# A change to a kernel

A Trainium2 kernel in Tile. Each change is traced through the code before it is run; then its result is given, and at the end why.

## The inputs

From the reference program:

~~~python
D_MODEL = 1024
BATCH = 1
SEQ = 256
DEPTH = 2
HEAD_DIM = 64
BRANCH_WIDTH = D_MODEL
N_BRANCH = 3
SSM_INNER = BRANCH_WIDTH
SSM_HEAD_DIM = 64
SSM_HEADS = SSM_INNER // SSM_HEAD_DIM
SSM_GROUPS = 4
SSM_HEADS_PER_GROUP = SSM_HEADS // SSM_GROUPS
SSM_STATE = 128
SSM_CONV_DIM = SSM_INNER + 2 * SSM_GROUPS * SSM_STATE
CONV_WIDTH = 4
SSD_CHUNK = 128
SWA_HEADS = BRANCH_WIDTH // HEAD_DIM
SWA_KV_HEADS = 4
SWA_GROUP = SWA_HEADS // SWA_KV_HEADS
SWA_WINDOW = 128
SWA_BLOCK = 128
FOX_HEADS = BRANCH_WIDTH // HEAD_DIM
FOX_BLOCK = 128
ROPE_THETA = 10000.0
NORM_EPS = 1e-6
IN_SIZES = (SSM_CONV_DIM, SSM_INNER, SSM_HEADS,
            SWA_HEADS * HEAD_DIM, SWA_KV_HEADS * HEAD_DIM, SWA_KV_HEADS * HEAD_DIM, BRANCH_WIDTH,
            FOX_HEADS * HEAD_DIM, FOX_HEADS * HEAD_DIM, FOX_HEADS * HEAD_DIM, FOX_HEADS, BRANCH_WIDTH,
            N_BRANCH * D_MODEL)
N_IN = sum(IN_SIZES)
DEPTH_2 = 1
MEM_LEN = 256
SSM_WIDTH = 512
SSM_GROUP = 16
SSM_STATE_2 = 64
def setup_inputs(seed=0):
    out = dict(first_inputs(seed))
    for name, value in second_inputs(seed + 1).items():
        if name != "x":
            out[name + "_2"] = value
    return out
def setup_inputs(seed=0):
    import zlib
    import numpy as np
    out = dict(_drawn_inputs(seed))
    spreads = {}
    factors = {'sinks': 3.731,
     'g_mem_2': 8.0,
     'lam_re_2': 64.0,
     'log_dt_2': 173.504,
     'c_im_2': 28.816,
     'g_q_2': 26.126,
     'g_k_2': 35.378,
     'g_qm_2': 6.594,
     'g_km_2': 7.961,
     'b_group_2': 52.976,
     'b_expert_2': 36.951,
     'lam_im_2': 8.0,
     'b_re_2': 8.0,
     'b_im_2': 8.0,
     'c_re_2': 8.0,
     'w_glu_2': 4.385,
     'g_ffn_2': 6.909}
    for name, (base, spread) in spreads.items():
        noise = np.random.default_rng([zlib.crc32(name.encode()), seed]).standard_normal(out[name].shape)
        drawn = base * np.exp(spread * noise) if base else spread * noise
        out[name] = __import__('jax').numpy.asarray(drawn.astype(out[name].dtype))
    for name, factor in factors.items():
        out[name] = (out[name] * factor).astype(out[name].dtype)
    return out
~~~

## The kernel

This version passes the check below. Parts that the changes do not touch are left out, as marked.

~~~python
import math
from contextlib import ExitStack, contextmanager
import numpy as np
import concourse.bass as bass
import concourse.tile as tile
from concourse import mybir
from concourse._compat import with_exitstack
import concourse._compat as _compat
def _warn_once_fixed(msg, *args, **kwargs):
    kwargs.pop("level", None)
_compat.warn_once_per_call_stack = _warn_once_fixed
_compat.log.warn_once_per_call_stack = _warn_once_fixed
# ... lines 13 to 25 left out
RAWX, RAWE = 4, 2
# ... lines 27 to 36 left out
for _n, _s in (("xbc", 2048), ("az", 1024), ("dt", 16), ("bq", 1024), ("bk", 256), ("bv", 256),
               ("bz", 1024), ("cq", 1024), ("ck", 1024), ("cv", 1024), ("cf", 16), ("cz", 1024),
# ... lines 39 to 41 left out
def host_consts():
# ... lines 43 to 56 left out
    inv = np.float32(10000.0) ** (-np.arange(0, 64, 2, dtype=np.float32) / np.float32(64))
    ang = (pos[:, None] * inv[None, :]).astype(np.float32)
    c["rope"] = np.stack([np.cos(ang), np.sin(ang)]).astype(np.float32)
    inv2 = (1.0 / (np.float32(10000.0) ** (np.arange(0, 64, 2, dtype=np.float32) / np.float32(64)))).astype(np.float32)
    c["inv"] = inv2[None, :]
# ... lines 62 to 74 left out
    OFF2[_n] = _o
    _o += _s
# ... lines 77 to 93 stand in the diff
"""
TWO_PI = 6.283185
def bcast_rows(ap, n, p=128):
    return bass.AP(tensor=ap.tensor, offset=ap.offset, ap=[[0, p], [1, n]])
@with_exitstack
def tile_model(ctx: ExitStack, tc: tile.TileContext, I: dict, out: bass.AP):
    nc = tc.nc
    V, S, G, T = nc.vector, nc.scalar, nc.gpsimd, nc.tensor
    const = ctx.enter_context(tc.tile_pool(name="const", bufs=1))
# ... lines 103 to 109 stand in the diff
    lay = phase.enter_context(ExitStack())
    lc = lay.enter_context(tc.tile_pool(name="lc", bufs=1))
    common = {"th", "P", "PT", "cva", "cvt", "rstd", "rstd3", "ss", "nm", "es", "lsum"}
    def wtile(shape, dt, name, bufs=2):
        return (scope[0] if name in common else scope[-1]).tile(shape, dt, name=name, bufs=bufs)
    @contextmanager
    def scoped(name):
        with tc.tile_pool(name=name, bufs=2) as p:
            scope.append(p)
            yield
            scope.pop()
    def mm(o, l, r, start, stop):
        T.matmul(o, l, r, start=start, stop=stop)
# ... lines 123 to 125 left out
    with tc.high_priority(100000):
        nc.sync.dma_start(x[:, 0], I["x"][0, 0:128, :])
        nc.sync.dma_start(row0, bcast_rows(I["norm_w"][0], 1024))
# ... lines 129 to 139 left out
    def late_consts():
        S.copy(ident_r, ident)
# ... lines 142 to 144 left out
        masks = wtile([128, 3, 128], F32, name="th")
        nc.sync.dma_start(masks, I["c_masks"].rearrange("m p n -> p m n"))
        S.copy(mask_r[:, 0, :], masks[:, 0, :])
        S.copy(mask_r[:, 1, :], masks[:, 1, :])
# ... lines 149 to 159 left out
    wcount, scount, share, knob = [0], [0], [SH1], [0]
# ... lines 161 to 173 left out
    def wsplit(raw, n):
        scount[0] += 1
        hi, lo = (f() for f in halves[scount[0] % len(halves)])
# ... lines 177 to 180 left out
    def packed(ps, raw, xT):
        hi, lo = (w.rearrange("p a (b n) -> p (a b) n", b=4) for w in wsplit(raw, 512))
# ... lines 183 to 187 left out
    def proj_tok(xT, src, c0, n, evict, KT=8):
        hv = wload(src, c0, n, KT)
        ps = [psum.tile([128, 512], F32, name="proj", bufs=3) for _ in range(2)]
        for i, (hi, lo) in enumerate(hv):
# ... lines 192 to 202 left out
    def proj_fm(xT, src, c0, n, evict, KT=8):
        for b0 in range(0, n // 128, 2):
            ps = [psum.tile([128, 512], F32, name="proj", bufs=3) for _ in range(2)]
            for k0 in range(0, KT, 4):
                hi, lo = (w.rearrange("p a (b n) -> p (a b) n", n=256)
                          for w in wpiece4(src, k0, c0 + b0 * 128))
                xh, xl = xT[k0 // 4]
                for b in range(2):
                    cs = slice(b * 128, b * 128 + 128)
# ... lines 212 to 223 left out
    def proj_plain(xf, src, c0, n, evict, KT=8):
        ps = [psum.tile([128, 512], F32, name="proj", bufs=3) for _ in range(2)]
        for k0 in range(0, KT, 2):
# ... lines 227 to 237 left out
    def unit(claim=False, dt=F32):
        u = act.tile([128, 1024], dt, name="u", bufs=16)
        if claim:
            G.memset(u[:, 0:1].bitcast(F32), 0.0)
        return u
    def merged_tiles():
        return [unit(), unit()]
    def tsplit(src, t, half, scale=1.0, whole=None):
        hi, lo = half
        tt = slice(t * 128, t * 128 + 128)
        ps = psum.tile([128, 4, 128], F32, name="tp", bufs=2)
# ... lines 249 to 262 left out
        S.activation(dst, xt, AF.Square, accum_out=ss)
        r = rstd_of(ss, 1, 1024)
        V.scalar_tensor_tensor(dst, xt, r[:, 0:1], w_ap, op0=OP.mult, op1=OP.mult)
    def load_row(ap, n, name="rowb", bufs=1):
        w = (const.tile if name == "rowb" else wtile)([128, n], F32, name=name, bufs=bufs)
        nc.sync.dma_start(w, bcast_rows(ap, n))
        return w
# ... lines 270 to 279 left out
    def mul_silu2(dst, ps):
        th = wtile([128, 512], F32, name="th")
        S.activation(th, ps, AF.Tanh, scale=0.5)
        V.scalar_tensor_tensor(th, th, 1.0, ps, op0=OP.add, op1=OP.mult)
        V.tensor_mul(dst, dst, th)
    def run_steps(order, steps, usual):
        for step in order.split():
            step, _, k = step.partition("/")
# ... lines 288 to 293 left out
        nh = len(heads)
# ... lines 295 to 314 left out
        tp = psum.tile([128, 4, 128], F32, name="tp", bufs=2)
# ... lines 316 to 327 left out
    def layer(l):
        W = I["w_in"][l]
        if l == 0:
            with tc.high_priority(100000):
                xT = normT(x, None, row0)
            late_consts()
        else:
            xT = normT(x, I["norm_w"][l])
        Rs = RT = negA = cw = None
        def a_steps():
# ... lines 338 to 343 left out
            rows = ((0, "dt", "dt_bias"), (16, "dt", "dt_bias"), (32, "cf", "f_bias"), (64, "dt", "dt_bias"),
# ... lines 345 to 379 left out
            tp = psum.tile([128, 4, 128], F32, name="tp", bufs=2)
# ... lines 381 to 386 left out
        def a_conv():
            nonlocal cw
            cw = wtile([128, 5, 16], F32, name="cw", bufs=1)
            cr = wtile([128, 128], F32, name="cwr", bufs=1)
# ... lines 391 to 393 left out
            tp = psum.tile([128, 4, 128], F32, name="tp", bufs=2)
# ... lines 395 to 433 left out
        def ev_xbc(c):
            def f(b, ps):
# ... lines 436 to 441 left out
                th = wtile([128, 256], F32, name="cvt")
# ... lines 443 to 454 left out
                tp = psum.tile([128, 4, 128], F32, name="tp", bufs=2)
# ... lines 456 to 461 left out
        def a_ssd(c, t):
# ... lines 463 to 473 left out
            for h0 in range(8 * c, 8 * c + 8, nh):
# ... lines 475 to 487 left out
                E = G if knob[0] and (h0 // nh) % knob[0] == knob[0] - 1 else V
# ... lines 489 to 500 left out
            sq = wtile([128, 512], F32, name="th")
# ... lines 502 to 518 left out
        def rope(dst, src, t, nh):
# ... lines 520 to 522 left out
            u = wtile([128, 512], F32, name="th")
            uv = u[:, :nh * 32].rearrange("p (h d) -> p h d", h=nh)
            E = G if knob[0] else V
# ... lines 526 to 531 left out
        def b_rope(t):
# ... lines 533 to 540 left out
            qr = unit()
# ... lines 542 to 546 left out
                tp = psum.tile([128, 4, 128], F32, name="tp", bufs=2)
# ... lines 548 to 550 left out
            tp = psum.tile([128, 4, 128], F32, name="tp", bufs=2)
# ... lines 552 to 555 left out
        def b_att(g, t):
# ... lines 557 to 565 left out
            def scores(h, o, first):
                mm(o, qT[g][:, h // 2, t * 128:t * 128 + 128], kT[h % 2][:, 2 * g + h // 4, :nS], first, False)
            for h0 in range(0, 8, nh):
                H = slice(8 * g + h0, 8 * g + h0 + nh)
                attn_heads(list(range(h0, h0 + nh)), scores,
                           lambda h, b: Q["kv"][:, b, 256 + 64 * (2 * g + h // 4):320 + 64 * (2 * g + h // 4)],
# ... lines 572 to 575 left out
        def z(i, c):
            if i not in zp:
                zp[i] = [half_pair(), half_pair()]
                if i == 0:
                    Q["nw"] = load_row(I["ssm_norm_w"][l], 1024)
            y = ybr[i][c]
            proj_tok(xT, W, OFF1["abc"[i] + "z"] + 512 * c, 512, lambda t, ps: mul_silu2(y[:, t], ps))
# ... lines 583 to 586 left out
        def gate(i, c):
            gb = load_row(I["gate_bias"][l, i, 512 * c:512 * c + 512], 512, name="gb", bufs=2)
# ... lines 589 to 592 left out
            proj_tok(xT, W, OFF1["gates"] + 1024 * i + 512 * c, 512, ev_g)
        def pr(i, c):
            if "m" not in Q:
                Q["m"] = merged_tiles()
            cs, gt, first = slice(512 * c, 512 * c + 512), gts[i, c], ("m", c) not in Q
            E = G if knob[0] else V
            Q["m", c] = True
            def ev_p(t, ps):
                m = Q["m"][t][:, cs]
                if first:
                    V.scalar_tensor_tensor(m, gt[:, t], 1.0, ps, op0=OP.add, op1=OP.mult)
                else:
                    V.scalar_tensor_tensor(gt[:, t], gt[:, t], 1.0, ps, op0=OP.add, op1=OP.mult)
# ... lines 606 to 612 stand in the diff
        for t in range(2):
            for c in range(2):
                tsplit(merged[t][:, 512 * c:512 * c + 512], t, pair[c], scale=0.5)
        return pair
    def layer_out(l, pair):
        for c in range(2):
            cs = slice(512 * c, 512 * c + 512)
# ... lines 620 to 632 stand in the diff
        V.tensor_scalar(nn, nn, -MAGIC, None, op0=OP.add)
        c1 = 6.28125
        c2 = float(np.float32(round((2 * math.pi - c1) * 2 ** 21) / 2 ** 21))
        c3 = 2 * math.pi - c1 - c2
# ... lines 637 to 658 stand in the diff
        V.tensor_scalar(ph, p, MAGIC, -MAGIC, op0=OP.add, op1=OP.add)
        V.tensor_sub(p, p, ph)
# ... lines 661 to 667 stand in the diff
        w = unit()
        n = w[:, 0:512]
        av, bv = arg[:, 0:512], w[:, 512:1024]
        full = [128, 2, 16, 16]
        tb = tsm[:, :, None, :].to_broadcast(full)
        def times(dst, src):
            V.tensor_tensor(dst.rearrange("p (k j t) -> p k j t", k=2, j=16), tb,
                            src[:, None, :, None].to_broadcast(full), op=OP.mult)
# ... lines 676 to 679 left out
        times(bv, pl)
        V.tensor_add(av, av, bv)
# ... lines 682 to 697 stand in the diff
        V.scalar_tensor_tensor(dst, t1, -0.693359375, dst, op0=OP.mult, op1=OP.add)
        V.scalar_tensor_tensor(dst, t1, 2.12194440e-4, dst, op0=OP.mult, op1=OP.add)
        V.tensor_scalar(t1, t1, -127.0, 127.0, op0=OP.max, op1=OP.min)
        V.tensor_scalar(t3, t1, 127.0, 8388608.0, op0=OP.add, op1=OP.mult)
        V.tensor_scalar(t2, dst, 1.0 / 5040, None, op0=OP.mult)
        for k in (720, 120, 24, 6, 2, 1):
# ... lines 704 to 718 stand in the diff
        V.reciprocal(dt, dt)
        V.tensor_mul(t1, n_re, lam[:, 0])
        V.tensor_mul(t2, n_im, lam[:, 1])
        V.tensor_add(t1, t1, t2)
        V.tensor_mul(f[:, 0], t1, dt)
        V.tensor_mul(t1, n_im, lam[:, 0])
        V.tensor_mul(t2, n_re, lam[:, 1])
# ... lines 726 to 754 stand in the diff
            bbf = self.bb.rearrange("p i c n -> p (i c n)")
            for a in range(2):
                ps_ = slice(64 * a, 64 * a + 64)
                for c, op in ((0, OP.subtract), (1, OP.add)):
                    base = bbf[ps_, 128 * c + 16 * a:128 * c + 16 * a + 16]
# ... lines 760 to 773 stand in the diff
            for c in range(2):
                T.transpose(tp[:, c, :], z[:, c].rearrange("p a d -> p (a d)"), ident)
# ... lines 776 to 787 stand in the diff
                               ap=[list(base.ap[0]), [stride, 2], [0, 16], [1, 16]])
            tu = unit()
            tw, tx = tu[:, 0:512], tu[:, 512:1024]
            v4 = lambda t: t.rearrange("p (c a b) -> p c a b", c=2, a=16)
            ca, sa = (cs[:, k + 256 + 16 * j:k + 272 + 16 * j][:, None, :, None].to_broadcast(full)
                      for k in (256, 848))
# ... lines 794 to 799 stand in the diff
            for c in range(2):
                mm(bu[:, 256 * c:256 * c + 256], self.bT[q][:, 2 * i + c, :], self.u[:, q, :], True, True)
            w, h = unit(), unit()
            A, B = w[:, 0:512], w[:, 512:1024]
            v2 = lambda t: t.rearrange("p (c s) -> p c s", c=2)
            hr, hi, m = h[:, 0:256], h[:, 256:512], h[:, 512:1024]
            V.tensor_tensor(v2(A), v2(bu), ct, op=OP.mult)
            V.tensor_tensor(v2(B), v2(bu), st, op=OP.mult)
            F.tensor_add(hr, A[:, 0:256], B[:, 256:512])
            F.tensor_sub(hi, A[:, 256:512], B[:, 0:256])
            rb = self.r[:, j:j + 1].to_broadcast([128, 256])
            V.tensor_tensor_scan(m[:, 0:256], rb, hr, 0.0, op0=OP.mult, op1=OP.add)
            V.tensor_tensor_scan(m[:, 256:512], rb, hi, 0.0, op0=OP.mult, op1=OP.add)
            V.tensor_tensor(v2(A), v2(m), ct, op=OP.mult)
            V.tensor_tensor(v2(B), v2(m), st, op=OP.mult)
            o = self.h[q][i // 2][:, 512 * (i % 2):512 * (i % 2) + 512]
            E.tensor_sub(o[:, 0:256], A[:, 0:256], B[:, 256:512])
            E.tensor_add(o[:, 256:512], B[:, 0:256], A[:, 256:512])
        def end(self, q):
# ... lines 819 to 826 stand in the diff
            V.tensor_mul(t, y, y)
            V.tensor_scalar(t, t, 0.044715, 1.0, op0=OP.mult, op1=OP.add)
# ... lines 829 to 831 left out
        def glu(self):
            out_ = unit().rearrange("p (q s) -> p q s", q=4)
            raw = [raw_piece(I["w_glu_2"][0], 0, 512, k0) for k0 in (0, 2)]
            for b0 in (0, 2):
                ps = [psum.tile([128, 512], F32, name="proj", bufs=3) for _ in range(2)]
                for b in range(2):
                    cs = slice(128 * (b0 + b), 128 * (b0 + b) + 128)
                    for K in range(4):
                        mm(ps[b][:, :256], raw[K // 2][:, K % 2, cs], self.u[:, K, :], K == 0, K == 3)
                for b in range(2):
                    th = wtile([128, 256], F32, name="cva")
                    S.activation(th, ps[b][:, :256], AF.Tanh, scale=0.25)
                    V.scalar_tensor_tensor(out_[:, b0 + b, :], th, 1.0, self.u[:, b0 + b, :], op0=OP.add, op1=OP.mult)
            return out_
    def rms_heads(src, nh, hd, grow, dst):
        sq = wtile([128, 512], F32, name="th")
# ... lines 848 to 857 left out
        else:
            S.activation(sq[:, :n], src, AF.Square)
            V.tensor_reduce(ss[:, :nh], sq[:, :n].rearrange("p (h d) -> p h d", h=nh), axis=AX.X, op=OP.add)
            rs = rstd_of(ss[:, :nh], nh, hd)
# ... lines 862 to 868 stand in the diff
        V.tensor_mul(dst[:, :, 0:32], x1, c)
        V.tensor_mul(uv, x2, s)
        V.tensor_sub(dst[:, :, 0:32], dst[:, :, 0:32], uv)
        V.tensor_mul(dst[:, :, 32:64], x2, c)
        V.tensor_mul(uv, x1, s)
        V.tensor_add(dst[:, :, 32:64], dst[:, :, 32:64], uv)
    def unit_row(ap):
        w = unit()
        nc.sync.dma_start(w, bcast_rows(ap, 1024))
# ... lines 878 to 890 left out
    def mem_kv(pair):
        kmT = unit().rearrange("p (j s) -> p j s", j=4)
        vm = unit().rearrange("p (t d) -> p t d", t=2)
        gk = load_row(I["g_km_2"][0], 128, name="gkm", bufs=1)
        def ev(t, ps):
            k = wtile([128, 512], F32, name="P")
            rms_heads(ps, 4, 128, gk, k)
            tp = psum.tile([128, 4, 128], F32, name="tp", bufs=2)
            for j in range(4):
                T.transpose(tp[:, j, :], k[:, j * 128:j * 128 + 128], ident)
            S.copy(kmT[:, :, t * 128:t * 128 + 128], tp)
        proj_tok(pair, I["w_mem_kv_2"][0], 0, 512, ev)
        proj_tok(pair, I["w_mem_kv_2"][0], 512, 512, lambda t, ps: S.copy(vm[:, t], ps))
        return kmT, vm
    def final_norm(wb):
        for t in range(2):
            h = unit()
            ss = wtile([128, 1], F32, name="ss")
            S.activation(h, x[:, t], AF.Square, accum_out=ss)
            r = rstd_of(ss, 1, 1024)
# ... lines 911 to 917 stand in the diff
            if pair is not None:
                wf = load_row(I["final_norm_w"], 1024)
# ... lines 920 to 931 stand in the diff
                final_norm(wf)
        def normed():
            nonlocal xT, xf
            xf = [unit().rearrange("p (k s) -> p k s", k=4) for _ in range(2)]
            xT = normT(x, None, wm, xf)
        def memory_kv():
            nonlocal kmT, vm
            kmT, vm = mem_kv(mpair)
        def inputs():
            nonlocal u_fm
            u_fm = unit().rearrange("p (q s) -> p q s", q=4)
            proj_fm(xT, W, OFF2["u"], 512, lambda b, ps: S.copy(u_fm[:, b, :], ps))
            s5.start(u_fm)
        gq = load_row(I["g_q_2"][0], 64, name="gq", bufs=1)
        V.tensor_scalar(gq, gq, 0.125, None, op0=OP.mult)
        gk = load_row(I["g_k_2"][0], 64, name="gk", bufs=1)
        gqm = load_row(I["g_qm_2"][0], 128, name="gqm", bufs=1)
# ... lines 949 to 951 left out
        qr, qT, iT, kT, vk = [], None, None, None, ()
        vd = wtile([128, 2, 64], F32, name="vd", bufs=1)
        wi = wtile([128, 2, 4], F32, name="wi", bufs=1)
        def ev_kv(t, ps):
# ... lines 956 to 977 stand in the diff
            iT = unit().rearrange("p (j s) -> p j s", j=4)
            kT = unit().rearrange("p (j s) -> p j s", j=4)
            G.memset(kT, 0.0)
            proj_tok(xT, W, OFF2["k"], 452, ev_kv)
            for t in range(2):
                tt = slice(t * 128, t * 128 + 128)
                tp = psum.tile([128, 4, 128], F32, name="tp", bufs=2)
                for j in range(4):
                    T.transpose(tp[:, j, :], qr[t][:, 512 + j * 128:640 + j * 128], ident)
                S.copy(iT[:, 0:2, tt], tp[:, 0:2, :])
# ... lines 988 to 990 left out
        def queries():
            nonlocal qT
            qT = unit().rearrange("p (j s) -> p j s", j=4)
            proj_tok(xT, W, OFF2["q"], 512, ev_q)
            for t in range(2):
                tp = psum.tile([128, 4, 128], F32, name="tp", bufs=2)
                for j in range(4):
                    T.transpose(tp[:, j, :], qr[t][:, j * 128:j * 128 + 128], ident)
                S.copy(qT[:, :, t * 128:t * 128 + 128], tp)
        def positions():
            nonlocal vk
            sb = unit(True)
            pk = wtile([128, 256], mybir.dt.int32, name="cva")
            nc.sync.dma_start(pk, bcast_rows(I["positions_2"][0], 256))
            pq = wtile([128, 2], mybir.dt.int32, name="pos_i", bufs=1)
# ... lines 1006 to 1008 left out
            ti = wtile([128, 256], mybir.dt.int32, name="cvt")
# ... lines 1010 to 1013 left out
            tq = wtile([128, 2, 2], mybir.dt.int32, name="tq", bufs=1)
# ... lines 1015 to 1017 left out
            vk = kh, kl, valid, isc, qf
# ... lines 1019 to 1063 left out
        def mem_q():
# ... lines 1065 to 1068 left out
                tp = psum.tile([128, 4, 128], F32, name="tp", bufs=2)
# ... lines 1070 to 1073 left out
        def memory(t):
            if t == 0:
                R["mem"] = half_pair()
# ... lines 1077 to 1080 left out
            def scores(h, o, first):
                mm(o, qmT[:, h, t * 128:t * 128 + 128], kmT[:, h, :], True, True)
            for h0 in (0, 2):
                attn_heads([h0, h0 + 1], scores, lambda h, b: vm[:, b, h * 128:h * 128 + 128], pv,
                           lambda h: slice(h * 128, h * 128 + 128), 256, lsum[:, h0:h0 + 2])
            head_norm(ym, pv, lsum, 1.0, nh=4)
            tsplit(ym, t, R["mem"])
        def gate(i, c):
            R["gate", i, c] = gt = unit().rearrange("p (t d) -> p t d", t=2)
            (proj_plain if i == 0 else proj_tok)(xf if i == 0 else xT, W, OFF2["gates"] + 1024 * i + 512 * c, 512,
                                                 lambda t, ps: S.activation(gt[:, t], ps, AF.Tanh, scale=0.5))
        def up(i, c):
            name, w = (("ssm", "w_up_ssm_2"), ("dsa", "w_up_dsa_2"), ("mem", "w_up_mem_2"))[i]
            gt = R["gate", i, c]
# ... lines 1095 to 1098 left out
            def ev_p(t, ps):
# ... lines 1100 to 1105 left out
                else:
                    V.scalar_tensor_tensor(gt[:, t], gt[:, t], 1.0, ps, op0=OP.add, op1=OP.mult)
                    (G if i == 1 else V).tensor_add(merged[t][:, cs_], merged[t][:, cs_], gt[:, t])
            (proj_plain if i == 0 else proj_tok)([R[name]], I[w][0], 512 * c, 512, ev_p, KT=4)
        def glu():
            R["ssm"] = s5.glu()
        def ahead(n):
            for _ in range(n):
# ... lines 1114 to 1120 stand in the diff
        merged = R["merged"]
# ... lines 1122 to 1131 left out
    kinds = dict(w=lambda: flat(wp.tile([128, 2, 512], F32, name="wraw", bufs=RAW)),
                 h=lambda: flat(wp.tile([128, 2, 512], F32, name="whi", bufs=WHI)),
                 l=lambda: flat(wp.tile([128, 2, 512], F32, name="wlo", bufs=WLO)),
# ... lines 1135 to 1141 stand in the diff
        turns[0] += 1
        if n < len(RING):
            w = kinds[RING[n]]()
            slots.append(w)
# ... lines 1146 to 1152 left out
    def fetch():
# ... lines 1154 to 1165 left out
        last.append(d)
        fetched.append(((nme, e, i), w))
# ... lines 1168 to 1173 left out
    def first_max(v, n, wts, oh, mx):
        r = v.shape[1]
        V.tensor_reduce(mx, v, axis=AX.X, op=OP.max)
        V.tensor_tensor(oh, v, mx[:, :, None].to_broadcast([128, r, n]), op=OP.is_equal)
        V.tensor_tensor(oh, oh, wts[:, None, :n].to_broadcast([128, r, n]), op=OP.mult)
        cm = wtile([128, 8], F32, name="fm_c")[:, :r]
        V.tensor_reduce(cm, oh, axis=AX.X, op=OP.max)
# ... lines 1181 to 1199 left out
    def moe(router):
# ... lines 1201 to 1205 left out
        V.tensor_scalar(ones, upper_f, 0.0, 1.0, op0=OP.mult, op1=OP.add)
# ... lines 1207 to 1220 left out
        R_ = lambda n, name: wtile([128, 2, n], F32, name=name, bufs=1)
        b_ = lambda v, n: v[:, :, None].to_broadcast([128, 2, n])
        with tc.high_priority(HPR):
            for c in range(2):
                for t in range(2):
                    cs = slice(512 * c, 512 * c + 512)
                    tsplit(x[:, t, cs], t, pair[c])
                    sq = wtile([128, 512], F32, name="th")
# ... lines 1229 to 1237 left out
            lgT = wtile([128, 512], F32, name="th")[:, 0:256]
# ... lines 1239 to 1242 left out
            tp = psum.tile([128, 4, 128], F32, name="tp", bufs=2)
            lg = wtile([128, 2, 36], F32, name="lg", bufs=1)
            for c in range(2):
                for t in range(2):
                    cs = slice(512 * c, 512 * c + 512)
# ... lines 1248 to 1256 left out
            mg, gate = (wtile([128, 2], F32, name=f"g{i}", bufs=1) for i in range(2))
# ... lines 1258 to 1308 left out
            tp = psum.tile([128, 4, 128], F32, name="tp", bufs=2).rearrange("p (k a) s -> p k (a s)", k=2)
# ... lines 1310 to 1314 left out
        def places(q, ohv, xg):
            got = []
            for a in range(2):
                rows = [ohv[:, t, 128 * a:128 * a + 128].bitcast(F32) for t in range(2)]
                tp = psum.tile([128, 4, 128], F32, name="tp", bufs=2)
# ... lines 1320 to 1348 left out
            hid = wtile([128, 512], F32, name="th")
# ... lines 1350 to 1353 left out
            tp = psum.tile([128, 4, 128], F32, name="tp", bufs=2)
# ... lines 1355 to 1372 left out
        def scatter(ys, c):
            cs = slice(512 * c, 512 * c + 512)
            for t in range(2):
                ps = psum.tile([128, 512], F32, name="pv", bufs=1) if t == 0 else \
                    psum.tile([128, 4, 128], F32, name="tp", bufs=2).rearrange("p a s -> p (a s)")
# ... lines 1378 to 1381 left out
        def store():
            for c in range(2):
                for t in range(2):
                    cs = slice(512 * c, 512 * c + 512)
                    nc.sync.dma_start(out[0, t * 128:(t + 1) * 128, cs], x[:, t, cs])
        xg, ohv = [], onehot(0)
        firsts.extend(unit(True) for _ in range(FIRST))
# ... lines 1389 to 1420 left out
        V.tensor_reduce(om, tm, axis=AX.X, op=OP.max)
        V.tensor_scalar(om, om, float(CAP), None, op0=OP.is_gt)
# ... lines 1423 to 1426 left out
        with tc.If(flag > 0):
# ... lines 1428 to 1433 left out
            turn, mine = wtile([128, 1], F32, name="turn", bufs=1), R_(32, "mine")
            V.memset(turn, 0.0)
            cw = wtile([128, 2], F32, name="cwo", bufs=1)
            xa = [unit().rearrange("p (k s) -> p k s", k=4) for _ in range(2)]
            for k in range(8):
                tp = psum.tile([128, 4, 128], F32, name="tp", bufs=2)
# ... lines 1440 to 1444 left out
            with tc.For_i(0, 32) as e:
                V.tensor_scalar(turn, turn, 1.0, None, op0=OP.add)
                V.tensor_scalar(tm, cnt_row[:, 0:32], turn[:, 0:1], None, op0=OP.is_equal)
                V.tensor_tensor(mine, left, tm[:, None, :].to_broadcast([128, 2, 32]), op=OP.mult)
                V.tensor_reduce(cw, mine, axis=AX.X, op=OP.add)
                at = lambda nme: I[nme][0, bass.ds(e, 1)].rearrange("o a b -> (o a) b")
                for t in range(2):
                    ts = slice(128 * t, 128 * t + 128)
                    pg, pu = (psum.tile([128, 512], F32, name="proj", bufs=3) for _ in range(2))
                    for ps, nme in ((pg, "w_gate_2"), (pu, "w_up_2")):
                        for i in range(4):
# ... lines 1456 to 1458 left out
                            for j in range(2):
                                k = 2 * i + j
                                mm(ps, xa[k // 4][:, k % 4, ts], w[:, 512 * j:512 * j + 512], k == 0, k == 7)
                    hid = wtile([128, 512], F32, name="th")
                    S.activation(hid, pg, AF.Silu, scale=c3[:, t, 0, 2:3])
                    V.scalar_tensor_tensor(hid, hid, cw[:, t:t + 1], pu, op0=OP.mult, op1=OP.mult)
                    hT = wtile([128, 4, 128], F32, name="hT", bufs=1)
                    tp = psum.tile([128, 4, 128], F32, name="tp", bufs=2)
# ... lines 1467 to 1469 left out
                    S.copy(hT, tp)
                    po = [psum.tile([128, 512], F32, name="sc", bufs=2) for _ in range(2)]
                    for k in range(4):
                        w = ring()
                        nc.sync.dma_start(w, at("w_down_2").rearrange("(p k) n -> p k n", k=4)[:, k])
                        for c in range(2):
                            mm(po[c], hT[:, k], w[:, 512 * c:512 * c + 512], k == 0, k == 3)
                    for c in range(2):
                        cs = slice(512 * c, 512 * c + 512)
                        V.tensor_add(x[:, t, cs], x[:, t, cs], po[c])
            store()
    def run_moe(router):
        phase.close()
# ... lines 1483 to 1492 stand in the diff
    run_moe(router)
_INS = ["x", "norm_w", "w_in", "conv_w", "conv_b", "dt_bias", "a_log", "d_skip", "ssm_norm_w", "sinks", "f_bias",
        "gate_bias", "w_proj", "w_out", "final_norm_w", "mem_2", "positions_2", "g_mix_2", "g_mem_2", "w_in_2",
        "lam_re_2", "lam_im_2", "log_dt_2", "b_re_2", "b_im_2", "c_re_2", "c_im_2", "d_skip_2", "w_glu_2", "g_q_2",
# ... lines 1497 to 1515 left out
~~~

## The check

Each version is built for the chip and then run in the instruction-level simulator with its race detector on. The run must end, and the outputs must be finite and agree with the reference within bounds. A version can fail by a data race, a semaphore race, a deadlock, NaN or inf, wrong values, a read of memory that it has not written, or a refusal by the build. The simulator fills memory that was never written with NaN and refuses most reads of bytes that still belong to an earlier tile. Tile gives a tile its slot at its first write; tiles of one tag take their slots in the order in which the code first writes them, while other ready work may be reordered; a deadlock over slots is found when the kernel is built.

## Change 1, to the kernel above

~~~diff
--- before.py
+++ after.py
@@ -77,17 +77,17 @@
 MAGIC = 12582912.0
 OWN = ("b", "as_", "br", "p")
 ORDER1 = ["""
-dt cq,1 cw cv,1 ax,0/6 cv,0 cq,0/3 ck,0 bk ck,1/6 ca,0,0 ca,1,0 ad,0 ax,1 ax,2 ca,1,1 g,2,1/6 ax,3/3 as_,0,0/0
-z,2,1/0 ca,0,1 g,2,0/3 ad,1 bq,0/0 as_,0,1/3 z,2,0/0 p,2,0/1 bq,1/0 as_,1,0/2 as_,1,1/2 br,0/1 p,2,1/0 z,0,1/6
-br,1/1 ba,1,0 ba,0,0 ba,0,1 g,0,1 g,1,0/3 z,0,0/6 g,1,1 z,1,0/2 ba,1,1 g,0,0/2 p,0,0/0 z,1,1/4 p,0,1 p,1,0/0
-p,1,1/1
+dt cq,1 cw sa cv,1 sp cl ax,0/6 mat,0 cv,0 mat,1 cq,0/3 mat,2 ck,0 mat,3 bk ck,1/6 turn,0 ca,0,0 turn,1 ca,1,0
+turn,2 ad,0 ax,1 turn,3 ax,2 ca,1,1 g,2,1/6 ax,3/3 as_,0,0/0 z,2,1/0 ca,0,1 g,2,0/3 ad,1 bq,0/0 as_,0,1/3 z,2,0/0
+p,2,0/1 bq,1/0 as_,1,0/2 as_,1,1/2 br,0/1 p,2,1/0 z,0,1/6 br,1/1 ba,1,0 ba,0,0 ba,0,1 g,0,1 g,1,0/3 z,0,0/6 g,1,1
+z,1,0/2 ba,1,1 g,0,0/2 p,0,0/0 z,1,1/4 p,0,1 p,1,0/0 p,1,1/1
 """, """
-cw cv,1 dt cq,1/6 ck,0 cq,0 ck,1 cv,0/2 bq,0/3 g,2,0 ax,1/2 g,2,1/6 ca,0,0 ca,1,0 bq,1 ca,0,1 ax,2/0 ax,0 z,2,0
-ax,3 ad,0 ca,1,1 ad,1 as_,0,0/1 as_,0,1/3 z,2,1 as_,1,0 g,1,0/3 bk/3 br,0 br,1/1 as_,1,1 z,0,0 ba,0,0 p,2,1/0
-z,0,1/6 ba,0,1 p,2,0/1 ba,1,0 g,0,1/3 ba,1,1 z,1,1/4 z,1,0/2 g,1,1 g,0,0 p,0,1/0 p,0,0 p,1,0/1 p,1,1/1
+cw cv,1 dt cq,1/6 ck,0 cq,0 ck,1 cv,0/2 bq,0/3 g,2,0 ax,1/2 g,2,1/6 ca,0,0 ca,1,0 bq,1 ca,0,1 ax,2/0 ax,0 z,2,0 ax,3
+ad,0 ca,1,1 ad,1 as_,0,0/1 as_,0,1/3 z,2,1 as_,1,0 g,1,0/3 bk/3 br,0 br,1/1 as_,1,1 z,0,0 ba,0,0 p,2,1/0 z,0,1/6
+ba,0,1 p,2,0/1 ba,1,0 g,0,1/3 ba,1,1 z,1,1/4 z,1,0/2 g,1,1 g,0,0 p,0,1/0 p,0,0 p,1,0/1 p,1,1/1
 """]
 ORDER2 = """
-ahead,2 mn sa sp lo wm nt kv prep,0 u/6 b,0,1/1 keys/6 vk mem_q sel,0 queries/3 mem,0 b,0,0/3 gate,2,1/6 mem,1 b,0,3/1
+ahead,2 mn sp lo wm nt kv prep,0 u/6 b,0,1/1 keys/6 vk mem_q sel,0 queries/3 mem,0 b,0,0/3 gate,2,1/6 mem,1 b,0,3/1
 gate,2,0/0 prep,1 up,2,0 up,2,1/0 b,1,0 sel,1 b,0,2/0 b,1,1/1 end,0 dsa,0 dsa,1 gate,1,1/0 b,1,2/2 b,1,3/1
 prep,2 gate,1,0 up,1,0/6 up,1,1/3 b,2,0 end,1 prep,3 b,2,2/2 b,3,0 b,3,2 b,2,1/1 b,2,3/1 gate,0,1 gate,0,0
 b,3,1/1 end,2 b,3,3/0 end,3 glu/2 up,0,1/2 up,0,0/2 ahead,6
@@ -103,7 +103,10 @@
     wp = ctx.enter_context(tc.tile_pool(name="wp", bufs=2))
     psum = ctx.enter_context(tc.tile_pool(name="psum", bufs=1, space=PS))
     act = ctx.enter_context(tc.tile_pool(name="act", bufs=1))
-    early = ctx.enter_context(tc.tile_pool(name="early", bufs=1, side="right"))
+    dram = ctx.enter_context(tc.tile_pool(name="dram", bufs=1, space=bass.MemoryType.DRAM))
+    made = ExitStack()
+    sp = made.enter_context(tc.tile_pool(name="s5", bufs=1, side="right"))
+    early = []
     phase = ctx.enter_context(ExitStack())
     wk = phase.enter_context(tc.tile_pool(name="wk", bufs=2))
     scope = [wk]
@@ -606,7 +609,7 @@
                     E.tensor_add(m, m, gt[:, t])
             proj_tok(zp[i], I["w_proj"][l, i], 512 * c, 512, ev_p)
         steps = dict(dt=a_steps, cw=a_conv, ck=c_k, cq=c_q, cv=c_v, ca=c_att, ax=a_x, ad=a_dt, as_=a_ssd, bq=b_q, bk=b_kv, br=b_rope, ba=b_att,
-                     z=z, g=gate, p=pr)
+                     z=z, g=gate, p=pr, sa=made_.sines, sp=made_.states, cl=made_.clear, mat=made_.mat, turn=made_.turn)
         run_steps(ORDER1[l], steps, SH1)
         merged = Q["m"]
         pair = [half_pair(), half_pair()]
@@ -620,13 +623,15 @@
             proj_tok(pair, I["w_out"][l], 512 * c, 512,
                      lambda t, ps: V.tensor_add(x[:, t, cs], x[:, t, cs], ps))
     def sin_args():
-        arg = unit()[:, 0:592]
-        pi_ = wtile([128, 2], mybir.dt.int32, name="pos_i", bufs=1)
+        au = unit()
+        arg, nn, rows, inv = au[:, 0:592], au[:, 592:656], au[:, 656:784], au[:, 784:816]
+        phi = au[:, 816:864].rearrange("p (a j) -> p a j", a=3)
+        pf = au[:, 864:866]
+        pi_ = sp.tile([128, 2], mybir.dt.int32, name="pos_i", bufs=1)
         nc.sync.dma_start(pi_, I["positions_2"][0].rearrange("(t p) -> p t", p=128))
-        pf = wtile([128, 2], F32, name="pos_f", bufs=1)
         V.tensor_copy(pf, pi_)
-        inv = load_row(I["c_inv"][0], 32, name="inv", bufs=1)
-        ang, nn = arg[:, 512:576], wtile([128, 64], F32, name="angn", bufs=1)
+        nc.sync.dma_start(inv, bcast_rows(I["c_inv"][0], 32))
+        ang = arg[:, 512:576]
         V.tensor_tensor(ang.rearrange("p (t d) -> p t d", t=2), inv[:, None, :].to_broadcast([128, 2, 32]),
                         pf[:, :, None].to_broadcast([128, 2, 32]), op=OP.mult)
         V.tensor_scalar(nn, ang, 1.0 / (2 * math.pi), MAGIC, op0=OP.mult, op1=OP.add)
@@ -637,22 +642,20 @@
         for c in (c1, c2, c3):
             V.scalar_tensor_tensor(ang, nn, -c, ang, op0=OP.mult, op1=OP.add)
         V.tensor_scalar(ang, ang, 3.1415925, -3.1415925, op0=OP.min, op1=OP.max)
-        rows = wtile([128, 128], F32, name="s5rows", bufs=1)
         V.memset(rows, 0.0)
         nc.sync.dma_start(rows[0:16, :], I["lam_re_2"][0].rearrange("(j a) p -> j (a p)", a=2))
         nc.sync.dma_start(rows[32:48, :], I["lam_im_2"][0].rearrange("(j a) p -> j (a p)", a=2))
-        ld = wtile([128, 2], F32, name="s5ld", bufs=1)
+        ld = sp.tile([128, 2], F32, name="s5ld", bufs=1)
         nc.sync.dma_start(ld[64:80, :], I["log_dt_2"][0].rearrange("(j a) -> j a", a=2))
         V.tensor_copy(rows[64:80, :].rearrange("p (a n) -> p a n", a=2), ld[64:80, :, None].to_broadcast([16, 2, 64]))
         tp = psum.tile([128, 4, 128], F32, name="tp", bufs=2)
         T.transpose(tp[:, 0, :], rows, ident)
-        lam = wtile([128, 2, 16], F32, name="s5lam", bufs=1)
+        lam = sp.tile([128, 2, 16], F32, name="s5lam", bufs=1)
         V.tensor_copy(lam[:, 0], tp[:, 0, 0:16])
         V.tensor_copy(lam[:, 1], tp[:, 0, 32:48])
-        dt = wtile([128, 16], F32, name="s5dt", bufs=1)
+        dt = sp.tile([128, 16], F32, name="s5dt", bufs=1)
         V.tensor_copy(dt, tp[:, 0, 64:80])
         exp_acc(dt, dt)
-        phi = wtile([128, 3, 16], F32, name="s5phi", bufs=1)
         p, ph, pl = phi[:, 0], phi[:, 1], phi[:, 2]
         V.tensor_mul(p, lam[:, 1], dt)
         V.tensor_scalar(p, p, 1.0 / (2 * math.pi), None, op0=OP.mult)
@@ -661,7 +664,7 @@
         V.tensor_scalar(ph, p, MAGIC / 65536, -MAGIC / 65536, op0=OP.add, op1=OP.add)
         V.tensor_sub(pl, p, ph)
         V.tensor_scalar(arg[:, 576:592], p, TWO_PI, None, op0=OP.mult)
-        tsm = wtile([128, 2, 16], F32, name="tsm", bufs=1)
+        tsm = sp.tile([128, 2, 16], F32, name="tsm", bufs=1)
         for k, step in enumerate((1, 16)):
             G.iota(tsm[:, k], pattern=[[step, 16]], base=0, channel_multiplier=0,
                    allow_small_or_imprecise_dtypes=True)
@@ -682,16 +685,16 @@
         V.tensor_scalar(n, av, MAGIC, -MAGIC, op0=OP.add, op1=OP.add)
         V.tensor_sub(av, av, n)
         V.tensor_scalar(av, av, TWO_PI, None, op0=OP.mult)
-        cs = wtile([128, 1440], F32, name="cs", bufs=1)
+        cs = sp.tile([128, 1440], F32, name="cs", bufs=1)
         S.activation(cs[:, 848:1440], arg, AF.Sin)
         S.activation(cs[:, 0:256], arg[:, 0:256], AF.Sin, scale=-1.0)
         S.activation(arg, arg, AF.Abs)
         S.activation(cs[:, 256:848], arg, AF.Sin, scale=-1.0, bias=half_pi)
         return cs, lam, dt
     def exp_acc(dst, src, shape_tag="ea"):
-        t1 = wtile([128, 16], F32, name=shape_tag + "1", bufs=1)
-        t2 = wtile([128, 16], F32, name=shape_tag + "2", bufs=1)
-        t3 = wtile([128, 16], mybir.dt.int32, name=shape_tag + "3", bufs=1)
+        t1 = sp.tile([128, 16], F32, name=shape_tag + "1", bufs=1)
+        t2 = sp.tile([128, 16], F32, name=shape_tag + "2", bufs=1)
+        t3 = sp.tile([128, 16], mybir.dt.int32, name=shape_tag + "3", bufs=1)
         V.tensor_scalar(dst, src, -200.0, 200.0, op0=OP.max, op1=OP.min)
         V.tensor_scalar(t1, dst, 1.0 / math.log(2.0), MAGIC, op0=OP.mult, op1=OP.add)
         V.tensor_scalar(t1, t1, -MAGIC, None, op0=OP.add)
@@ -704,15 +707,15 @@
             V.scalar_tensor_tensor(t2, t2, 1.0 / k, dst, op0=OP.add, op1=OP.mult)
         V.scalar_tensor_tensor(dst, t2, 1.0, t3.bitcast(F32), op0=OP.add, op1=OP.mult)
     def s5_params(cs, lam, dt):
-        r = wtile([128, 16], F32, name="s5r", bufs=1)
+        r = sp.tile([128, 16], F32, name="s5r", bufs=1)
         V.tensor_mul(r, lam[:, 0], dt)
         exp_acc(r, r)
-        nt = wtile([128, 4, 16], F32, name="s5cs", bufs=1)
+        nt = sp.tile([128, 4, 16], F32, name="s5cs", bufs=1)
         n_re, n_im, t1, t2 = (nt[:, i] for i in range(4))
         V.tensor_mul(n_re, cs[:, 832:848], r)
         V.tensor_scalar(n_re, n_re, -1.0, None, op0=OP.add)
         V.tensor_mul(n_im, cs[:, 1424:1440], r)
-        f = wtile([128, 2, 16], F32, name="s5f", bufs=1)
+        f = sp.tile([128, 2, 16], F32, name="s5f", bufs=1)
         V.tensor_mul(t1, lam[:, 0], lam[:, 0])
         V.tensor_mul(t2, lam[:, 1], lam[:, 1])
         V.tensor_add(dt, t1, t2)
@@ -726,29 +729,37 @@
         V.tensor_sub(t1, t1, t2)
         V.tensor_mul(f[:, 1], t1, dt)
         return r, f
-    class S5:
-        def __init__(self, cs, r, f):
-            self.cs, self.r, self.f = cs, r, f
-            self.bT, self.h = {}, {}
-            self.pm = wtile([128, 2, 2], F32, name="s5pm", bufs=1)
+    class Made:
+        def __init__(self):
+            self.rot = [dram.tile([128, 1024], F32, name=f"rot{n}") for n in range(8)]
+            self.mats = [dram.tile([128, 2, 1024], F32, name=f"mats{n}") for n in range(4)]
+            self.misc = dram.tile([128, 144], F32, name="misc")
+        def sines(self):
+            self.par = sin_args()
+        def states(self):
+            cs = self.cs = self.par[0]
+            r, self.f = s5_params(*self.par)
+            nc.sync.dma_start(self.misc[:, 0:64], cs[:, 768:832])
+            nc.sync.dma_start(self.misc[:, 64:128], cs[:, 1360:1424])
+            nc.sync.dma_start(self.misc[:, 128:144], r)
+            self.pm = sp.tile([128, 2, 2], F32, name="s5pm", bufs=1)
             nc.sync.dma_start(self.pm.rearrange("p a b -> p (a b)"), I["c_cmask"])
-            self.dsk = wtile([128, 4], F32, name="s5d", bufs=1)
-            nc.sync.dma_start(self.dsk, I["d_skip_2"][0].rearrange("(q p) -> p q", p=128))
+        def clear(self):
             self.bb = unit().rearrange("p (i c n) -> p i c n", i=4, c=2)
             G.memset(self.bb, 0.0)
             self.cz = unit().rearrange("p (c i n) -> p c i n", c=2, i=4)
             G.memset(self.cz, 0.0)
-        def start(self, u_fm):
-            self.u = u_fm
-        def prep(self, q):
-            bs = wtile([128, 2, 4, 16], F32, name="s5b")
-            cr = wtile([128, 2, 64], F32, name="s5c")
+        def mat(self, q):
+            u = unit()
+            bs = u[:, 0:128].rearrange("p (c i h) -> p c i h", c=2, i=4)
+            cr = u[:, 128:256].rearrange("p (c d) -> p c d", c=2)
+            tb = u[:, 256:512].rearrange("p (c n) -> p c n", c=4)
+            z = u[:, 512:768].rearrange("p (c a d) -> p c a d", c=2, a=2)
             for c, (b_, c_) in enumerate((("b_re_2", "c_re_2"), ("b_im_2", "c_im_2"))):
                 nc.sync.dma_start(bs[:, c], I[b_][0].rearrange("(j a) p h -> (a p) j h", a=2)[:, 4 * q:4 * q + 4])
                 nc.sync.dma_start(cr[:, c], I[c_][0].rearrange("g h p -> (g h) p")[128 * q:128 * q + 128, :])
             fr = self.f[:, 0, 4 * q:4 * q + 4, None].to_broadcast([128, 4, 16])
             fi = self.f[:, 1, 4 * q:4 * q + 4, None].to_broadcast([128, 4, 16])
-            tb = wtile([128, 4, 64], F32, name="s5t", bufs=1)
             tbv = tb.rearrange("p c (i h) -> p c i h", i=4)
             for k, (c, ff) in enumerate(((0, fr), (1, fi), (1, fr), (0, fi))):
                 V.tensor_tensor(tbv[:, k], bs[:, c], ff, op=OP.mult)
@@ -760,14 +771,14 @@
                     dst = bass.AP(tensor=base.tensor, offset=base.offset,
                                   ap=[list(base.ap[0]), [288, 4], [1, 16]])
                     V.tensor_tensor(dst, tbv[ps_, 2 * c], tbv[ps_, 2 * c + 1], op=op)
-            bT = self.bT[q] = unit().rearrange("p (k n) -> p k n", k=8)
+            bT = unit()
             bb8 = self.bb.rearrange("p i c n -> p (i c) n")
             for k0 in (0, 4):
                 tp = psum.tile([128, 4, 128], F32, name="tp", bufs=2)
                 for k in range(4):
                     T.transpose(tp[:, k, :], bb8[:, k0 + k, :], ident)
-                S.copy(bT[:, k0:k0 + 4, :], tp)
-            z = wtile([128, 2, 2, 64], F32, name="s5z", bufs=1)
+                S.copy(bT[:, 128 * k0:128 * k0 + 512].rearrange("p (k n) -> p k n", k=4), tp)
+            nc.sync.dma_start(self.mats[q][:, 0], bT)
             V.tensor_tensor(z, cr[:, :, None, :].to_broadcast([128, 2, 2, 64]),
                             self.pm[:, :, :, None].to_broadcast([128, 2, 2, 64]), op=OP.mult)
             tp = psum.tile([128, 4, 128], F32, name="tp", bufs=2)
@@ -776,12 +787,10 @@
             czf = self.cz.rearrange("p c i n -> p (c i n)")
             dst = bass.AP(tensor=czf.tensor, offset=czf.offset, ap=[list(czf.ap[0]), [512, 2], [160, 4], [1, 32]])
             S.copy(dst, tp[:, 0:2, :].rearrange("p c (i n) -> p c i n", i=4))
-            self.h[q] = [unit() for _ in range(2)]
-        def block(self, q, i):
-            j = 4 * q + i
-            E, F = (G if knob[0] & m else V for m in (1, 2))
+            nc.sync.dma_start(self.mats[q][:, 1], czf)
+        def turn(self, j):
+            cs = self.cs
             full = [128, 2, 16, 16]
-            cs = self.cs
             def pairs(k0, stride):
                 base = cs[:, k0 + 16 * j:k0 + 16 * j + 16]
                 return bass.AP(tensor=base.tensor, offset=base.offset,
@@ -794,6 +803,29 @@
             G.tensor_tensor(v4(tw), pairs(256, 592), ca, op=OP.mult)
             G.tensor_tensor(v4(tx), pairs(0, 256), sa, op=OP.mult)
             G.tensor_tensor(tw, tw, tx, op=OP.add)
+            nc.sync.dma_start(self.rot[j // 2][:, 512 * (j % 2):512 * (j % 2) + 512], tw)
+    class S5:
+        def __init__(self):
+            self.bT, self.cz, self.h = {}, {}, {}
+            self.rr = wtile([128, 144], F32, name="s5m", bufs=1)
+            nc.sync.dma_start(self.rr, made_.misc)
+            self.rope, self.r = self.rr[:, 0:128], self.rr[:, 128:144]
+            self.dsk = wtile([128, 4], F32, name="s5d", bufs=1)
+            nc.sync.dma_start(self.dsk, I["d_skip_2"][0].rearrange("(q p) -> p q", p=128))
+        def start(self, u_fm):
+            self.u = u_fm
+        def prep(self, q):
+            b, c = unit(), wtile([128, 1024], F32, name="s5cz", bufs=1)
+            nc.sync.dma_start(b, made_.mats[q][:, 0])
+            nc.sync.dma_start(c, made_.mats[q][:, 1])
+            self.bT[q] = b.rearrange("p (k n) -> p k n", k=8)
+            self.cz[q] = c.rearrange("p (c i n) -> p c i n", c=2, i=4)
+            self.h[q] = [unit() for _ in range(2)]
+        def block(self, q, i):
+            j = 4 * q + i
+            E, F = (G if knob[0] & m else V for m in (1, 2))
+            tw = wtile([128, 512], F32, name="s5rot", bufs=3)
+            nc.sync.dma_start(tw, made_.rot[j // 2][:, 512 * (j % 2):512 * (j % 2) + 512])
             two = [128, 2, 256]
             ct, st = tw[:, None, 0:256].to_broadcast(two), tw[:, None, 256:512].to_broadcast(two)
             bu = psum.tile([128, 512], F32, name="sc", bufs=2)
@@ -819,8 +851,8 @@
             ps = psum.tile([128, 512], F32, name="pv", bufs=1)
             for i in range(4):
                 o = self.h[q][i // 2][:, 512 * (i % 2):512 * (i % 2) + 512]
-                mm(ps[:, 0:256], self.cz[:, 0, i, :], o[:, 0:256], i == 0, False)
-                mm(ps[:, 0:256], self.cz[:, 1, i, :], o[:, 256:512], False, i == 3)
+                mm(ps[:, 0:256], self.cz[q][:, 0, i, :], o[:, 0:256], i == 0, False)
+                mm(ps[:, 0:256], self.cz[q][:, 1, i, :], o[:, 256:512], False, i == 3)
             y = self.u[:, q, :]
             V.scalar_tensor_tensor(y, y, self.dsk[:, q:q + 1], ps[:, 0:256], op0=OP.mult, op1=OP.add)
             t = wtile([128, 256], F32, name="cva")
@@ -862,7 +894,7 @@
             V.tensor_tensor(dv, sv, rs[:, :nh, None].to_broadcast([128, nh, hd]), op=OP.mult)
         V.tensor_tensor(dv, dv, grow[:, None, :].to_broadcast([128, nh, hd]), op=OP.mult)
     def rope2(dst, src, cs, t, nh):
-        c, s = (cs[:, k + 512 + 32 * t:k + 544 + 32 * t][:, None, :].to_broadcast([128, nh, 32]) for k in (256, 848))
+        c, s = (cs[:, k + 32 * t:k + 32 * t + 32][:, None, :].to_broadcast([128, nh, 32]) for k in (0, 64))
         x1, x2 = src[:, :, 0:32], src[:, :, 32:64]
         u = wtile([128, 512], F32, name="th")
         uv = u[:, :nh * 32].rearrange("p (h d) -> p h d", h=nh)
@@ -911,7 +943,7 @@
             V.scalar_tensor_tensor(x[:, t], x[:, t], r[:, 0:1], wb, op0=OP.mult, op1=OP.mult)
     def block2(pair=None):
         W = I["w_in_2"][0]
-        mpair = xT = xf = kmT = vm = u_fm = s5 = wm = wf = par = None
+        mpair = xT = xf = kmT = vm = u_fm = s5 = wm = wf = None
         def memory_norm():
             nonlocal mpair, wf
             mpair = mem_norm()
@@ -920,12 +952,9 @@
         def norm_weights():
             nonlocal wm
             wm = unit_row(I["g_mix_2"][0])
-        def sines():
-            nonlocal par
-            par = sin_args()
         def states():
             nonlocal s5
-            s5 = S5(par[0], *s5_params(*par))
+            s5 = S5()
         def finish_layer():
             if pair is not None:
                 layer_out(1, pair)
@@ -956,22 +985,22 @@
             kn = wtile([128, 64], F32, name="kn")
             rms_heads(ps[:, 0:64], 1, 64, gk, kn)
             kk = qr[t][:, 768:896].rearrange("p (a d) -> p a d", a=2)
-            rope2(kk[:, 0:1], kn[:, None, :], par[0], t, 1)
+            rope2(kk[:, 0:1], kn[:, None, :], s5.rope, t, 1)
             V.tensor_copy(kk[:, 1], kk[:, 0])
             S.copy(vd[:, t], ps[:, 64:128])
             qn = wtile([128, 256], F32, name="cva")
             S.mul(qn, ps[:, 128:384], 0.125)
-            rope2(qr[t][:, 512:768].rearrange("p (h d) -> p h d", h=4), qn.rearrange("p (h d) -> p h d", h=4), par[0], t, 4)
+            rope2(qr[t][:, 512:768].rearrange("p (h d) -> p h d", h=4), qn.rearrange("p (h d) -> p h d", h=4), s5.rope, t, 4)
             kin = wtile([128, 64], F32, name="kn")
             S.copy(kin, ps[:, 384:448])
             kk = qr[t][:, 896:1024].rearrange("p (a d) -> p a d", a=2)
-            rope2(kk[:, 0:1], kin[:, None, :], par[0], t, 1)
+            rope2(kk[:, 0:1], kin[:, None, :], s5.rope, t, 1)
             V.tensor_copy(kk[:, 1], kk[:, 0])
             S.mul(wi[:, t], ps[:, 448:452], 0.5)
         def ev_q(t, ps):
             qn = wtile([128, 512], F32, name="P")
             rms_heads(ps, 8, 64, gq, qn)
-            rope2(qr[t][:, 0:512].rearrange("p (h d) -> p h d", h=8), qn.rearrange("p (h d) -> p h d", h=8), par[0], t, 8)
+            rope2(qr[t][:, 0:512].rearrange("p (h d) -> p h d", h=8), qn.rearrange("p (h d) -> p h d", h=8), s5.rope, t, 8)
         def keys():
             nonlocal iT, kT
             qr.extend(unit() for _ in range(2))
@@ -1114,7 +1143,7 @@
                 fetch()
         steps = dict(keys=keys, queries=queries, mem_q=mem_q, mem=memory, sel=select, dsa=dsa, gate=gate, up=up, glu=glu,
                      vk=positions, ahead=ahead,
-                     mn=memory_norm, wm=norm_weights, sa=sines, sp=states, lo=finish_layer, nt=normed, kv=memory_kv,
+                     mn=memory_norm, wm=norm_weights, sp=states, lo=finish_layer, nt=normed, kv=memory_kv,
                      u=inputs, **{n: lambda *a, n=n: getattr(s5, n)(*a) for n in ("prep", "block", "end")})
         steps["b"] = steps.pop("block")
         run_steps(ORDER2, steps, SH2)
@@ -1135,7 +1164,7 @@
                  T=lambda: flat(act.tile([128, 4, 256], F32, name="Thi", bufs=4)),
                  t=lambda: flat(act.tile([128, 4, 256], F32, name="Tlo", bufs=4)),
                  x=lambda: extra[0].tile([128, 1024], F32, name="wx", bufs=RAWX),
-                 e=lambda: early.tile([128, 1024], F32, name="we", bufs=RAWE),
+                 e=lambda: early[0].tile([128, 1024], F32, name="we", bufs=RAWE),
                  b=lambda: const.tile([128, 1024], F32, name="rowb", bufs=1), u=unit)
     def ring():
         n = turns[0]
@@ -1483,10 +1512,13 @@
         scope[:] = [ctx.enter_context(tc.tile_pool(name="moe", bufs=2))]
         extra.append(ctx.enter_context(tc.tile_pool(name="wx", bufs=1)))
         moe(router)
+    made_ = Made()
     with scoped("b1"):
         layer_out(0, layer(0))
         pair = layer(1)
     lay.close()
+    made.close()
+    early.append(ctx.enter_context(tc.tile_pool(name="early", bufs=1, side="right")))
     with scoped("b2"):
         block2(pair)
         router = router_weights()
~~~

### Trace

**Step 1. The hunks in order.**
- `ORDER1`: layer 0 gains `sa sp cl mat,0..3 turn,0..3`. The layer 1 text is only rewrapped. `ORDER2` drops `sa`.
- Pools: a DRAM pool `dram`, and a right-side pool `sp` inside an ExitStack `made`. `early` becomes an empty list.
- `layer` steps gain `sa`, `sp`, `cl`, `mat` and `turn`, all bound to `made_`.
- `sin_args`, `exp_acc`, `s5_params`: small tiles move to `sp`. `rows`, `inv`, `phi`, `nn` and `pf` become slices of one unit `au`.
- New class `Made`: DRAM tiles `rot` (8 of [128,1024]), `mats` (4 of [128,2,1024]) and `misc` ([128,144]), with methods that fill them.
- `S5`: `prep` and `block` now load from those tiles. `cz` becomes a dictionary per q, and `end` indexes `self.cz[q]`.
- `rope2` offsets become 0 and 64, on `s5.rope`.
- `block2` loses `sines` and `par`. `ring` uses `early[0]`. The tail creates `made_`, closes `made`, then opens `early`.

**Step 2. The slices of `au`.** Is there an overlap? `arg` is 0:592, `nn` 592:656, `rows` 656:784, `inv` 784:816, `phi` 816:864 (3×16 = 48) and `pf` 864:866. They are disjoint and end below 1024. `ang = arg[:, 512:576]` and `arg[:, 576:592]` stay inside `arg`. `rows` gets `V.memset(rows, 0.0)` before its three partial fills, so the transpose reads only written bytes. `inv` is filled by its DMA before the multiply, and `pf` by `V.tensor_copy(pf, pi_)`. Closed.

**Step 3. `misc` and the rope offsets.** The old cosine for t was `cs[:, 256 + 512 + 32t]`, which is 768 to 831 over t = 0, 1. The sine was 848 + 512 = 1360 to 1423. `states` stores `cs[:, 768:832]` into 0:64, `cs[:, 1360:1424]` into 64:128 and `r` into 128:144. The loader reads all 144 columns as `self.rr`, and `rope2` takes 32t and 64 + 32t. `self.r` is `rr[:, 128:144]`, 16 columns. The values agree and every byte of `misc` has a writer.

**Step 4. `mats`.** `mat,0` to `mat,3` all stand in `ORDER1[0]`. Each writes `self.mats[q][:, 0]` from `bT` and `self.mats[q][:, 1]` from `czf`.
- `bT` is filled for k0 = 0 (columns 0:512) and k0 = 4 (512:1024), so all 1024 columns are written before the DMA.
- `czf` has 1024 columns, zeroed by `G.memset(self.cz, 0.0)` in `cl`, which precedes `mat,0`.
- The scratch unit has `bs` 0:128 (2·4·16), `cr` 128:256, `tb` 256:512 and `z` 512:768, with no overlap.
- In `prep`, q runs 0, 1, 2, 3, matching the four writers.

A DMA must not read what an earlier DMA is still writing: the Trainium skill's DMA page says only the completion semaphore orders them. Here both ends are tiles of a Tile pool, and Tile derives the waits from their access history.

**Step 5. `rot`, the rotations.** Which j does the reader need, and which does the writer cover? The reader in `block` has `j = 4 * q + i` and loads `made_.rot[j // 2][:, 512 * (j % 2):512 * (j % 2) + 512]`. `ORDER2` lists `b,0,0` through `b,3,3`:
- q = 0 gives j = 0, 1, 2, 3.
- q = 1 gives 4, 5, 6, 7.
- q = 2 gives 8 to 11.
- q = 3 gives 12 to 15, so all 16 halves of the 8 tiles are read.

The writer is `turn(self, j)`. It takes `base = cs[:, k0 + 16 * j:k0 + 16 * j + 16]`, builds one 512-column `tw`, and stores it with one `nc.sync.dma_start(self.rot[j // 2][:, 512 * (j % 2):512 * (j % 2) + 512], tw)`. There is no loop over i in it. One call fills one half tile.

**Step 6. Counting the calls of `turn`.** In the new `ORDER1[0]` the occurrences are `turn,0 ca,0,0`, `turn,1 ca,1,0`, `turn,2 ad,0` and `turn,3 ax,2`. That is four. `ORDER1[1]` begins `cw cv,1 dt cq,1/6` and holds no `turn`. `ORDER2` holds none, and its step dictionary has no such name. `mat` ends with the `czf` store and does not call `turn`.

By hand:
- turn 0 writes `rot[0][:, 0:512]` and turn 1 writes `rot[0][:, 512:1024]`.
- turns 2 and 3 fill `rot[1]`.
- `rot[2]` to `rot[7]` have no writer.

Could `run_steps` expand `turn,0` into four calls? Part of its body is left out. The printed part splits on blanks and then at `/`. Comma arguments reach `mat(q)`, `prep(q)` and `z(i, c)` as plain indices, and nothing printed suggests an expansion.

**Step 7. Following the gap.** The first reader past the writers is `b,1,0`: j = 4, loading `made_.rot[2][:, 0:512]` into `tw`. Those DRAM bytes were never written, so they hold NaN. `ct` and `st` are views of `tw`, so `A` and `B` would be NaN, then the scans, `o` and the output matmuls in `end`. Every schedule meets this, since no instruction for the missing writes exists. `dram.tile` at construction writes nothing, so these six tiles never get a write. A refusal at build is conceivable for that reason, but the root is still a read of unwritten memory.

**Step 8. Space and `early`.** `sp` holds `cs` at 5760 B plus about 1 KiB of small tiles, below the 8192 B of the two `we` slots it replaces. In the b2 scope, `s5rot` (3×2048), `s5cz` (4096) and `s5m` (576) add 10816 B. What leaves is `cs`, the `s5b`, `s5c`, `s5t` and `s5z` group (4096 B) and smaller tiles, about 12000 B. No growth. `early.append(...)` precedes `block2`, whose `ahead,2` is the first printed possible use of `early[0]`.

**Step 9. Units in layer 0.** `cl` holds two of 16 units until `mat,3`; each `mat` takes two more and each `turn` one. The holders of the layer's other units are partly left out, so the peak cannot be formed. No printed line shows a cycle.

**Step 10. Weighing.** The certain fault is the count of `turn`: 4 writers for 16 readers. Slot pressure is only possible. The forecast is a read of never-written DRAM in `rot[2]` at j = 4. NaN in the outputs is the next label if the simulator lets the load through, and a builder refusal comes after that.

Verdict before the run: it reads memory that it has not written, or goes out of bounds (chance of passing: 4 in 100).

### Result

The version produced NaN or inf.

~~~text
NonfiniteError: rot2_96 has 65536 nan elements, 100%
~~~

## Trying a fix

Step 6 of the trace found this fault. `rot2_96` is the DRAM tile `rot[2]`, and 65536 elements are 128 × 512, one half tile as loaded at j = 4. The repair has to supply halves 4 to 15. Taking the argument of `turn` as q gives four halves per listed call, as `mat` and `prep` count.

~~~diff
--- before.py
+++ after.py
@@ -789,5 +789,8 @@
             S.copy(dst, tp[:, 0:2, :].rearrange("p c (i n) -> p c i n", i=4))
             nc.sync.dma_start(self.mats[q][:, 1], czf)
-        def turn(self, j):
+        def turn(self, q):
+            for j in range(4 * q, 4 * q + 4):
+                self.half(j)
+        def half(self, j):
             cs = self.cs
             full = [128, 2, 16, 16]
~~~

The calls `turn,0` to `turn,3` now cover j = 0 to 15, so all 16 halves of the eight `rot` tiles have one writer each. Twelve more units are taken in layer 0, but each is free after its own store and waits for nothing later, so the peak need of one call stays the same. Left over is a second fault in block 2 that the NaN hid, such as in `s5cz` with one buffer. Chance of passing: 88 in 100.

The patched version passed the check.

The pass confirms that four looped calls fill all 16 halves and that the extra units in layer 0 fit; the feared second fault in `s5cz` did not show. It does not confirm "as loaded at j = 4", since the message names no half and j = 5 reads the other half of `rot[2]`. The patched version was not run on a chip. It cures the fault, giving up the spacing of single halves between steps: each call now makes four.

## Why change 1 failed

The deciding rule comes from the code and the stated NaN fill: a stored half is readable only if some call of its writer covers that index, and ordering cannot supply a write that no instruction makes. Before the change, `block` built its rotation from `cs` just before use, which protected it.

A chip would be harmed too: nothing writes those bytes, so q = 1, 2 and 3 would rotate by whatever HBM held (not run).

The trace in hindsight. The cause was reached: Step 6 decided it by counting the calls of `turn` against the reads of Step 5, and Step 7 named the tile. The checker reported it at that tile, where Step 10's forecast placed the read. Only the label differed: the verdict named a read of unwritten memory, and Step 10 put NaN second and in the outputs, while the result was NaN found in the DRAM tile itself.

Deciding steps that hold are 5 and 6. Step 6 rested on a guess about the partly left-out `run_steps`; the runs bear it out, since `turn,0` was not expanded. Step 7's conceivable builder refusal is settled: the failing program was built and ran. Step 9's slot doubt is settled as well: the patched version takes sixteen units in `turn`, one after another in layer 0, and passes.

To carry over. When per-use work is moved into a stored table filled by scheduled steps, compare the indices that the writer's calls cover, with any loop inside the writer counted, against every index the reader forms.
